# A change to a kernel

A Trainium2 kernel in raw Bass. Each change is traced through the code before it is run; then its result is given, and at the end why.

## The inputs

From the reference program:

~~~python
D_MODEL = 1024
BATCH = 1
SEQ = 1024
DEPTH = 1
N_HEADS_ATTN = 8
N_KV_GROUPS = 2
HEADS_PER_GROUP = N_HEADS_ATTN // N_KV_GROUPS
HEAD_DIM = 64
ATTN_WIDTH = N_HEADS_ATTN * HEAD_DIM
KV_WIDTH = N_KV_GROUPS * HEAD_DIM
CMP_BLOCK = 32
CMP_STRIDE = 16
CMP_HIDDEN = 2 * HEAD_DIM
SEL_BLOCK = 64
N_SEL = 16
WINDOW = 512
SEL_QCHUNK = 32
WIN_QBLOCK = 128
ROPE_THETA = 10000.0
FORCE_SCORE = 1.0e4
MASK_VALUE = -1.0e30
SSM_WIDTH = 256
SSM_GROUP = 16
SSM_GROUPS = SSM_WIDTH // SSM_GROUP
SSM_STATE = 64
DT_MIN = 0.001
DT_MAX = 0.1
NORM_EPS = 1e-6
N_BRANCHES = 2
IN_SPLITS = (ATTN_WIDTH, 6 * KV_WIDTH, 3 * N_HEADS_ATTN, ATTN_WIDTH,
             SSM_WIDTH, SSM_WIDTH, N_BRANCHES * D_MODEL)
IN_WIDTH = sum(IN_SPLITS)
IN_OFFSETS = tuple(int(v) for v in np.cumsum(IN_SPLITS)[:-1])
kernel_name = "hybrid_nsa_s5_gated_block"
~~~

The reference program's inputs, by name, type and shape:

~~~text
x: float32 [1, 1024, 1024]
c: float32 [1, 1024]
w_ada: float32 [1, 1024, 3072]
b_ada: float32 [1, 3072]
norm_gain: float32 [1, 1024]
w_in: float32 [1, 1024, 4376]
pe_cmp_k: float32 [1, 32, 64]
w_cmp_k1: float32 [1, 2048, 128]
b_cmp_k1: float32 [1, 128]
w_cmp_k2: float32 [1, 128, 64]
pe_cmp_v: float32 [1, 32, 64]
w_cmp_v1: float32 [1, 2048, 128]
b_cmp_v1: float32 [1, 128]
w_cmp_v2: float32 [1, 128, 64]
lam_re: float32 [1, 16, 64]
lam_im: float32 [1, 16, 64]
log_dt: float32 [1, 16]
b_re: float32 [1, 16, 64, 16]
b_im: float32 [1, 16, 64, 16]
c_re: float32 [1, 16, 16, 64]
c_im: float32 [1, 16, 16, 64]
d_skip: float32 [1, 256]
w_glu: float32 [1, 256, 512]
w_proj_attn: float32 [1, 512, 1024]
w_proj_ssm: float32 [1, 256, 1024]
w_out: float32 [1, 1024, 1024]
final_gain: float32 [1024]
~~~

## The kernel

This version passes the check below. Parts that the changes do not touch are left out, as marked.

~~~python
import math
import numpy as np
import concourse.bass as bass
from concourse import mybir
P = 128
SEQ = 1024
D_MODEL = 1024
KT = D_MODEL // P
ST = SEQ // P
HALF = 512
NC_HALF = SEQ // HALF
HEADS, GROUPS, HD = 8, 2, 64
HPG = HEADS // GROUPS
CMP_BLOCK, CMP_STRIDE = 32, 16
NCMP = (SEQ - CMP_BLOCK) // CMP_STRIDE + 1
PAIRS = CMP_BLOCK // 2
CMP_HIDDEN = 2 * HD
WIN_TILES = 512 // P
EPS = 1e-6
MASK = -1.0e30
MAX_FLOOR = -1.0e29
TINY = 1.0e-30
SG, SC, SS = 16, 16, 64
SW = SG * SC
SSM_T = SG // 2
CH = 8
NCH = SEQ // CH
IN_W = 4376
COL_Q, COL_KV, COL_GATE, COL_U, COL_ZS, COL_MA, COL_MS = 0, 512, 1280, 1816, 2072, 2328, 3352
NGATE = 3 * HEADS
ROUND = 1.5 * 2.0 ** 23
TWO_PI_1, TWO_PI_2, TWO_PI_3 = 6.28125, 0.0019350051879882812, 3.019915981956753e-07
SIN_2PI = 6.2831845
VW = HD + 2
PROWS = 56
CHUNKS = [(COL_U, 256), (COL_ZS, 256), (COL_Q, 256), (COL_Q + 256, 256), (COL_KV, 256),
          (COL_GATE, 280), (COL_KV + 256, 256), (COL_KV + 512, 256), (COL_GATE + 280, 256)]
U_, ZS_, Q0_, Q1_, KC_, Z0_, KS_, KW_, Z1_ = range(9)
CW = 280
R_H = 16544
R_K = R_H + 65536
R_V = R_K + 32768
R_Q = R_V + 8448
R_Z = R_Q + 16384
R_O = R_Z + 16384
R_W = R_O + 8192
R_C = R_W + 5 * CW * 4 * KT
# ... lines 48 to 69 left out
    def __init__(self, eng, sem):
        self.eng, self.sem, self.n = eng, sem, 0
    def mark(self, ins):
        self.n += 1
        ins.then_inc(self.sem, 1)
    def wait(self):
        self.eng.wait_ge(self.sem, self.n)
    def link(self, ins):
        self.mark(ins)
        self.wait()
def head_units():
    units = []
    for c in range(NC_HALF):
        units.append((0, c, 0, c * HALF, (c + 1) * HALF, False, False))
    for c in range(NC_HALF):
        for j in range(4 * c + 4):
            q0 = max(P * j, HALF * c)
            units.append((1, c, j, q0, HALF * (c + 1), P * j >= HALF * c, False))
    for c in range(NC_HALF):
        order = range(4) if c == 0 else (3, 0, 1, 2, 4, 5, 6, 7)
        for j in order:
            q0, q1 = max(P * j, HALF * c), min(P * (j + WIN_TILES + 1), HALF * (c + 1))
            last = j + WIN_TILES
            units.append((2, c, j, q0, q1, P * j >= HALF * c, HALF * c <= P * last < HALF * (c + 1)))
    return units
LAG = 3
SPARE_ACC = (1, 5)
def opening_plan():
    def pair(i):
        return [("MX", 0, i), ("MW", 0, i)]
    plan = [("GS",), ("Z", 0, 0, KT), ("KT", 2 * ST - 2), ("KT", 2 * ST - 1), ("PL", 0), ("Z", 1, 0, KT), ("MQ", 0, 0),
            ("MQ", 0, 1), ("PQ", 1)]
    for i in range(ST):
        plan += pair(i) + [("Z", 2 + i // 2, 4 * (i % 2), 4 * (i % 2) + 4)]
    plan += [("MC", 0, p) for p in range(4)]
    plan += [("Z", 6, 0, KT), ("MM", 0, 0), ("Z", 7, 0, KT), ("MM", 0, 1), ("PL", 1)]
    return plan
def attention_plan():
    units = head_units()
    nu = len(units)
    plan = opening_plan()
    last_of = {}
    for u, t in enumerate(units):
        last_of[(t[0], t[1])] = u
    closes = {u: k for k, u in enumerate(sorted(last_of.values()))}
    pending = []
    total = HEADS * nu
    for e in range(total + LAG + 4):
        h, u = divmod(e, nu)
        more = h + 1 < HEADS and e < total
        if e < total:
            plan.append(("S", e))
        due = [n for t, n in pending if t == e - 1]
        maxima = more and 3 <= u < 3 + 2 * ST and u % 2 == 1
        if maxima:
            i = (u - 3) // 2
            plan += [("ND", n, part) for n in due for part in (2, 3)]
            plan += [("MX", h + 1, i), ("MW", h + 1, i)]
        v = e - LAG
        if 0 <= v < total:
            plan.append(("V", v))
            if v % nu in closes:
                k = closes[v % nu]
                pending.append((e + {0: 3, 1: 4}.get(k, 2), 6 * (v // nu) + k))
        if more and u in (0, 1):
            plan.append(("MQ", h + 1, u))
        if more and u in (21, 25):
            plan.append(("MM", h + 1, (u - 21) // 4))
        if more and u == 2 and h >= 1:
            plan.append(("PL", h + 1))
        norm = [n for t, n in pending if t == e]
        plan += [("N", n) for n in norm]
        parts = [[("ND", n, 0), ("ND", n, 1)] for n in norm]
        parts += [[("ND", n, 2), ("ND", n, 3)] for n in due if not maxima]
        if more and u in (18, 19):
            parts += [[("MC", h + 1, 2 * (u - 18)), ("MC", h + 1, 2 * (u - 18) + 1)]]
        for group in zip(*parts):
            plan += group
        if more and u == 19 and h + 2 < HEADS:
            plan.append(("PQ", h + 2))
    plan.insert(plan.index(("V", total - LAG)) + 1, ("SD",))
    assert pending[-1][0] + 1 < total + LAG + 4 and len(pending) == 6 * HEADS
    b7_after, n = {}, 0
    for step in plan:
        n += step[0] == "MM" or (step[0] == "MQ" and step[1] > 0) or (step[0] == "ND" and step[2] == 3)
        b7_after[step] = n
    return units, plan, b7_after
def build(nc, x, c, w_ada, b_ada, norm_gain, w_in, pe_cmp_k, w_cmp_k1, b_cmp_k1, w_cmp_k2,
          pe_cmp_v, w_cmp_v1, b_cmp_v1, w_cmp_v2, lam_re, lam_im, log_dt, b_re, b_im,
          c_re, c_im, d_skip, w_glu, w_proj_attn, w_proj_ssm, w_out, final_gain,
          t_rope, t_ident, t_masks, t_cmpq, t_cmpt, t_ramp, t_aug, out, stop_after=None):
    F, R, B = mybir.dt.float32, mybir.dt.float32r, mybir.dt.bfloat16
    ALU, ACT, AX = mybir.AluOpType, mybir.ActivationFunctionType, mybir.AxisListType
    def at(name, shape, dt, offset):
        return nc.alloc_sbuf_tensor_at(name, shape, dt, offset=offset)
    def f(ap):
        return ap.bitcast(F)
# ... lines 167 to 186 left out
    def w_parts(w):
        if w == KW_:
            return kwhi, kwlo
        if w == Z1_:
            return z1hi, z1lo
        return whi[w % 2], wlo[w % 2]
    def w_raw(w):
        return z1raw if w == Z1_ else wraw
# ... lines 195 to 197 left out
    def const(name, shape, dt, size=4):
        n = size * int(np.prod(shape[1:]))
        t = at(name, shape, dt, top[0])
        top[0] += (n + 31) // 32 * 32
        return t
# ... lines 203 to 284 left out
    NPT = 4
# ... lines 286 to 291 left out
    NW = 12
# ... lines 293 to 303 left out
    gstage = at("gstage", [P, HALF], F, R_W + 12288)
    gacc = at("gacc", [P, D_MODEL], F, R_C)
    ohi = at("ohi", [P, KT, D_MODEL], R, R_H)
    olo = at("olo", [P, KT, D_MODEL], R, R_H + 32768)
# ... lines 308 to 316 left out
    def out_weights(k):
        return (ohi_first[:, k, :], olo_first[:, k, :]) if k < 2 else (ohi[:, k, :], olo[:, k, :])
# ... lines 319 to 322 left out
    bank = [nc.alloc_psum_tensor(f"bank{i}", [P, HALF], F) for i in range(2)]
    slc_max = nc.alloc_psum_tensor("slc_max", [P, SEQ], F)
    win_max = nc.alloc_psum_tensor("win_max", [P, SEQ], F)
    bank += [slc_max[:, 0:HALF], slc_max[:, HALF:SEQ], win_max[:, 0:HALF], win_max[:, HALF:SEQ]]
    bank += [nc.alloc_psum_tensor(f"bank{i}", [P, HALF], F) for i in (6, 7)]
    bank = [b[:, :] for b in bank]
    def max_no(h, i):
        return ST * h + i
    names = {}
    def sem(name):
        names[name] = nc.alloc_semaphore(name)
        return names[name]
    units, plan, b7_after = attention_plan()
    NU = len(units)
    def acc_bank(n):
        return slc_max[:, HALF:SEQ] if n % 6 in SPARE_ACC else bank[6]
# ... lines 339 to 351 left out
    s_ch_d, s_ch_a, s_ch_p = sem("s_ch_d"), sem("s_ch_a"), sem("s_ch_p")
    s_masks = sem("s_masks")
    s_one = {}
    def once(name):
        if name not in s_one:
            s_one[name] = sem("s_" + name)
        return s_one[name]
    UU = 4
# ... lines 360 to 365 left out
    NH = KT + 1
    SUM_BANK = (2, 1, 4, 5)
    COLUMN_BANK = (0, 6, 7, 6)
    def h_parts(k):
        return [slice(0, HALF), slice(HALF, SEQ)] if k == 0 else [slice(0, SEQ)]
    def read_count(table, n):
        return sum(1 for w, _ in unit_list[:n] if table[w])
    def unit_bank(n):
        w, i = unit_list[n]
        if w == U_:
            return bank[i]
        if w == Z1_:
            return bank[(6, 3, 6, 1, 6, 1, 6, 1)[i]]
        return bank[4 + (n - UU) % 4]
    FILLS = (["klag"] * 4 + ["gt"] * 4 + ["bu"] * 4 + ["y"] * 4 + ["yt"] * 4
# ... lines 381 to 384 left out
    KC_ORDER = [("P", KC_, 0), ("P", KC_, 1), ("P", KC_, 2), ("y",), ("P", KC_, 3), ("yt", 0), ("yt", 1), ("P", KC_, 4),
# ... lines 386 to 389 left out
    KC_READS = [step for step in KC_ORDER if step != ("P", KC_, 4)]
    KC_READS.insert(KC_READS.index(("kc", 3)) + 1, ("P", KC_, 4))
    ATT_BANK = (0, 1, 5, 6, 3, 7, 0, 1)
    def key_fill(m):
        return first["ks"] + m if m < ST else first["kw"] + m - ST
    C_RE, C_IM = c_re[0], c_im[0]
    ud = nc.dram_tensor("ud", (SW, CH, NCH), F, kind="Internal").ap()
    with nc.Block() as block:
        @block.sync
        def _(sp):
            ada_view = w_ada[0, :, 0:2048].rearrange("(a q p) (m j f) -> a j m p q f", a=2, q=4, m=2, j=4)
            def load_ada(j):
                for a_ in range(2):
                    for m in range(2):
                        sp.dma_start(ada[:, a_, j, :, m, :], ada_view[a_, j, m]).then_inc(s_blk[j], 16)
            def load_x(i):
                sp.dma_start(xs[:, i, :], x[0, P * i:P * i + P, :]).then_inc(s_x[i], 16)
            w_view = w_in[0].rearrange("(k p) n -> p k n", p=P)
            def load_w(w):
                c0, n = CHUNKS[w]
                sp.dma_start(w_raw(w)[:, :, 0:n], w_view[:, :, c0:c0 + n]).then_inc(s_raw, 16)
# ... lines 411 to 461 left out
            def slot_parts(n):
                nb, kind = divmod(n, 2)
                gate = COL_MA if kind == 0 else COL_MS
                proj = w_proj_attn if kind == 0 else w_proj_ssm
                kp = 4 if kind == 0 else 2
                return nb, gate, proj, kp
# ... lines 468 to 486 left out
            sp.wait_ge(once("merged"), 2 * KT)
            sp.wait_ge(once("dgate"), 4 * KT)
            sp.dma_start(gbias[:, :], b_ada[0:1, 2048:3072].to_broadcast([P, D_MODEL])).then_inc(once("gbias"), 16)
            sp.dma_start(fgb[:, :], final_gain.rearrange("(a n) -> a n", a=1).to_broadcast([P, D_MODEL]))\
# ... lines 491 to 499 left out
            for hf in range(2):
                s = slice(HALF * hf, HALF * hf + HALF)
                sp.wait_ge(once("y"), ST + hf)
                sp.dma_start(out[0, P * (ST - 1):P * ST, s], yr[(ST - 1) % 2][:, s]).then_inc(once("out1"), 16)
# ... lines 504 to 506 left out
        def _(pool):
            ch = Chain(pool, s_ch_p)
            def tt(o, a, b, op):
                return nc.gpsimd.tensor_tensor(o, a, b, op)
# ... lines 511 to 516 left out
            for gp in range(2):
                half = slice(SS * gp, SS * gp + SS)
                for dst, src in ((bb[0], b_re), (bb[1], b_im)):
                    pool.dma_start(dst[half, :, :], src[0].rearrange("(t g) s c -> g s t c", g=2)[gp], **sl)\
# ... lines 521 to 538 left out
            J = [P, SSM_T, 9]
# ... lines 540 to 573 left out
            def pw_rev(q):
                return pw[:, q, :, 7::-1].unsqueeze(3).to_broadcast(G4)
            def bb4(q):
                return bbar[q][:, :, :].unsqueeze(2).to_broadcast(G4)
# ... lines 578 to 586 left out
            def pw9(q):
                return pw[:, q, :, :].unsqueeze(3).to_broadcast(C4)
            def ct4(q):
                return ct[q][:, :, :].unsqueeze(2).to_broadcast(C4)
# ... lines 591 to 613 left out
            pool.wait_ge(once("lags"), 1)
            pool.wait_ge(once("efn"), 2)
            ch.link(tt(ecos[:, :, :], ecos[:, :, :], ecos[:, :, :], ALU.mult))
            nc.gpsimd.tensor_scalar(ecos[:, :, :], ecos[:, :, :], -2.0, 1.0, ALU.mult, ALU.add)\
                .then_inc(once("ecos"), 1)
            def split_w(w):
                n = CHUNKS[w][1]
                pool.wait_ge(s_whi, w + 1)
                tt(wlo[w % 2][:, :, 0:n], wraw[:, :, 0:n], f(whi[w % 2][:, :, 0:n]), ALU.subtract).then_inc(s_wlo, 1)
            pool.wait_ge(once("rot"), 1)
            split_w(5)
            for n in range(4):
                nb, cc = divmod(n, 2)
                pool.wait_ge(once("glusig"), n + 1)
                v = so[:, nb, cc * HALF:(cc + 1) * HALF]
                tt(v, v, sg[:, :], ALU.mult).then_inc(once("glugate"), 1)
            split_w(6)
            pool.wait_ge(once("cmpdone"), GROUPS)
            for b in range(2):
                ch.link(nc.gpsimd.memset(f(vhi[b][:, :, :, HD:VW]), 1.0))
                nc.gpsimd.tensor_copy(k2[b][HD:P, :, :],
                                      aug[HD:P, b + 1:b + 2].unsqueeze(1).to_broadcast([HD, GROUPS, SEQ]))\
                    .then_inc(once("k2aug"), 1)
                pool.wait_ge(once("k2aug"), b + 1)
            n_dup = n_low = n_sum = 0
            for step in [("PQ", 0)] + plan:
                if step[0] == "PQ":
                    if n_low:
                        pool.wait_ge(once("plo_cmp"), n_low)
                    if n_sum:
                        pool.wait_ge(once("norm"), n_sum)
                    n_dup += 1
                    pool.wait_ge(once("qhi"), step[1] + 1)
                    nc.gpsimd.tensor_copy(qc1[:, :, 1, :], f(qc1[:, :, 0, :])).then_inc(once("qdup"), 1)
                elif step[0] == "S" and units[step[1] % NU][0] == 0:
                    e = step[1]
                    pool.wait_ge(once("qdup"), n_dup)
# ... lines 651 to 656 left out
                    tt(phi[e % NPT][HD:P, :], pt[e % NPT][HD:P, :], f(phi[e % NPT][HD:P, :]), ALU.subtract)\
                        .then_inc(once("plo_cmp"), 1)
                elif step[0] == "ND" and step[2] == 3 and step[1] % 6 >= 2:
                    n = step[1]
                    h, r = divmod(n, 6)
# ... lines 662 to 669 left out
                    tt(dst, dst, otmp[:, :, :], ALU.add).then_inc(once("norm"), 1)
                    if r >= 4 and h < HEADS - 2:
                        pool.wait_ge(once("norm"), n_sum)
                        tt(dst, dst, zs[:, 4 * cc:4 * cc + 4, HD * h:HD * h + HD], ALU.mult).then_inc(once("az"), 1)
                        pool.wait_ge(once("az"), 2 * h + cc + 1)
            pool.wait_ge(once("norm"), 4 * HEADS)
            for n in range(2 * KT):
                k, hf = divmod(n, 2)
                dst = gacc[:, HALF * hf:HALF * hf + HALF]
                if n > 0:
                    ch.wait()
# ... lines 681 to 685 left out
                else:
# ... lines 687 to 689 left out
                    if n < 2 * KT - 1:
                        ch.mark(ins)
            ins.then_inc(once("gacc"), 1)
        @block.scalar
        def _(act):
            ch = Chain(act, s_ch_a)
            def a(o, i, fn=ACT.Copy, **kw):
                return nc.scalar.activation(o, i, fn, **kw)
# ... lines 698 to 722 left out
            def split_w(w):
                n = CHUNKS[w][1]
                act.wait_ge(s_raw, 16 * (w + 1))
                if w >= 2:
                    act.wait_ge(s_unit, unit_no[(w - 1, 0)])
                a(w_parts(w)[0][:, :, 0:n], w_raw(w)[:, :, 0:n]).then_inc(s_whi, 1)
            def modulation_rows(j):
                act.wait_ge(s_mod, j + 1)
                if j >= 2:
                    act.wait_ge(once("mcol"), j - 1)
                a(mrow[j % 2][:, :, :], bank[SUM_BANK[j]].rearrange("p (m f) -> p m f", m=4)).then_inc(once("mrow"), 1)
            def h_high(k):
                for m, cols in enumerate(h_parts(k)):
                    act.wait_ge(s_h32, m + 1 if k == 0 else k + 2)
                    a(ht_hi[:, k, cols], xt[:, k, cols]).then_inc(s_hhi, 1)
            def fill(n):
                act.wait_ge(s_tr, n + 1)
                return bank[n % 2]
# ... lines 741 to 777 left out
            def query_tile(w, i):
                n = unit_no[(w, i)]
                act.wait_ge(s_unit, n + 1)
                a(qa[:, 2 * (w - Q0_):2 * (w - Q0_) + 2, i, :], unit_bank(n)[:, 0:256].rearrange("p (b d) -> p b d", b=2))\
                    .then_inc(s_eva, 1)
# ... lines 783 to 821 left out
            def gelu_rows(q):
                ctile, jh = divmod(q, 2)
                bk = fill(first["yt"] + q)
                a(yt[:, ctile, :].rearrange("p (n j) -> p j n", j=CH)[:, 4 * jh:4 * jh + 4, :],
                  bk.rearrange("p (j n) -> p j n", j=4), ACT.Gelu_apprx_tanh).then_inc(s_trf, 1)
            def kc_values(i):
                n = unit_no[(KC_, i)]
                act.wait_ge(s_evd, read_count(reads_d, n + 1))
                if i >= 4:
                    act.wait_ge(s_tr, first["kc"] + 4)
                src = unit_bank(n)[:, P:2 * P].rearrange("p (g d) -> p g d", g=GROUPS)
                a(catc[i % 4][:, 1, :, :, :], src.unsqueeze(2).to_broadcast([P, GROUPS, 2, HD])).then_inc(s_eva, 1)
            def token_rows(m):
                hf, q = divmod(m, 4)
                bk = fill(first["kc"] + m)
                r, g = divmod(q, 2)
                a(t2[0:HD, r, g, hf * HALF:(hf + 1) * HALF], bk[0:HD, :]).then_inc(once("t2a"), 1)
            def glu_gate(n):
                act.wait_ge(once("glu"), 2 * n + 1)
                if n >= 1:
                    act.wait_ge(once("glugate"), n)
                a(sg[:, :], bank[2], ACT.Sigmoid).then_inc(once("glusig"), 1)
            def z_tile(i):
                if i == 5:
                    split_w(KS_)
                n = unit_no[(Z0_, i)]
                act.wait_ge(s_unit, n + 1)
                act.wait_ge(s_evd, read_count(reads_d, n + 1))
                if i == 0:
                    act.wait_ge(once("gluo"), 4)
                if i == 4:
                    act.wait_ge(s_tr, first["kc"] + 8)
                a(zs[:, i, 0:256], unit_bank(n)[:, NGATE:NGATE + 256], ACT.Silu).then_inc(s_eva, 1)
            for step in KC_READS:
                if step[0] == "P" and step[1] == KC_:
                    kc_values(step[2])
                elif step[0] == "yt":
# ... lines 859 to 871 left out
            def key_high(m):
                bk = fill(key_fill(m))
                b, i = divmod(m, ST)
                a(k1[b][:, :, P * i:P * i + P], bk[:, 0:2 * P].rearrange("p (g s) -> p g s", g=GROUPS))\
                    .then_inc(once("k1"), 1)
            def attention_step(step):
                if step[0] == "Z" and step[3] < KT:
                    return
                elif step[0] == "Z":
# ... lines 881 to 888 left out
                elif step[0] == "PQ":
# ... lines 890 to 900 left out
                    a(qc1[:, :, 0, :], v, scale=1.0 / math.sqrt(HD)).then_inc(once("qhi"), 1)
                elif step[0] == "MQ" and step[1] == 0:
                    hf = step[2]
                    bk = fill(first["q"] + hf)
                    act.wait_ge(s_trf, first["q"] + hf)
                    a(q1[0][:, hf * HALF:(hf + 1) * HALF], bk).then_inc(s_trf, 1)
                elif step[0] == "MQ":
                    h, hf = step[1:]
                    act.wait_ge(once("qt"), 2 * h + hf - 1)
                    a(q1[h % 2][:, hf * HALF:(hf + 1) * HALF], bank[7]).then_inc(once("b7"), 1)
                elif step[0] == "MM":
                    h, hf = step[1:]
                    act.wait_ge(once("mt"), 2 * h + hf + 1)
# ... lines 914 to 935 left out
            for m in range(2 * ST):
                if m == ST + 4:
                    split_w(Z1_)
                act.wait_ge(once("krot"), m + 1)
                if m >= 2:
                    act.wait_ge(s_tr, key_fill(m - 2) + 1)
# ... lines 942 to 945 left out
            attention_step(("PQ", 0))
            for step in plan:
                attention_step(step)
            def split_d(n):
                rows = KT + (4 if n % 2 == 0 else 2)
                act.wait_ge(once(f"draw{n % 2}"), 32 * (n // 2 + 1))
                if n >= 2:
                    act.wait_ge(once("dgate"), 2 * (n - 1))
                    act.wait_ge(once("dproj"), 2 * (n - 1))
                a(dhi[n % 2][:, 0:rows, :], draw[n % 2][:, 0:rows, :]).then_inc(once("dhi"), 1)
            for n in range(8):
                b, hf = divmod(n, 2)
                act.wait_ge(once("att"), n + 1)
                if n == 0:
                    act.wait_ge(once("azl"), 2)
                a(at_hi[:, b, hf * HALF:(hf + 1) * HALF], bank[ATT_BANK[n]]).then_inc(once("athi"), 1)
            for r in range(2):
                a(so_hi[:, r, :], so[:, r, :]).then_inc(once("sohi"), 1)
            split_d(1)
            def split_m(i, k0=0, k1_=KT):
                a(mhi[i % 2][:, k0:k1_, :], mt[:, k0:k1_, P * i:P * i + P]).then_inc(once("mhi"), 1)
            def split_o(k):
                act.wait_ge(s_blk[k], 80 if k < 4 else 16)
                a(out_weights(k)[0], oraw[:, k, :]).then_inc(once("ohi"), 1)
            for nb in range(KT):
                for kind in range(2):
                    for cc in range(NC_HALF):
                        m = 4 * nb + 2 * kind + cc
                        act.wait_ge(once("dgate"), m + 1)
                        if m >= 1:
                            act.wait_ge(once("dmul"), m)
                        a(dsig[:, :], bank[2 * ((m + 1) % 4)], ACT.Sigmoid).then_inc(once("dsig"), 1)
                    if 2 * nb + kind + 2 < 2 * KT:
                        split_d(2 * nb + kind + 2)
                    elif kind == 0:
                        act.wait_ge(once("dproj"), 4 * KT)
                        act.wait_ge(once("merged"), 2 * KT - 2)
                        split_m(0, 0, KT - 1)
                        for k in range(2):
                            split_o(k)
            act.wait_ge(once("dgate"), 4 * KT)
            for k in range(2, KT):
                split_o(k)
                if k == 3:
                    act.wait_ge(once("merged"), 2 * KT)
                    split_m(0, KT - 1, KT)
            for i in range(ST):
                if i + 1 < ST:
                    if i >= 1:
                        act.wait_ge(once("ounit"), 2 * i)
                    split_m(i + 1)
                if i < ST - 1:
                    act.wait_ge(once("res"), i + 1)
                    if i >= 1:
                        act.wait_ge(once("osq"), i)
                    a(ojunk[:, :], yr[i % 2][:, :], ACT.Square, accum_out=oss[:, 0, i:i + 1]).then_inc(once("osq"), 1)
                else:
                    for hf in range(2):
                        s = slice(HALF * hf, HALF * hf + HALF)
                        act.wait_ge(once("res"), ST + hf)
                        act.wait_ge(once("osq"), i + hf)
                        a(ojunk[:, s], yr[i % 2][:, s], ACT.Square, accum_out=(oss[:, 0, i:i + 1], olast[:, 0:1])[hf])\
# ... lines 1008 to 1011 left out
        def _(dve):
            ch = Chain(dve, s_ch_d)
            V = nc.vector
            def tt(o, a, b, op):
                return V.tensor_tensor(o, a, b, op)
# ... lines 1017 to 1021 left out
            def scaled_tokens(b):
                four = slice(4 * b, 4 * b + 4)
                dve.wait_ge(s_sq, 4 * b + 4)
                V.tensor_scalar(ss[:, four], ss[:, four], 1.0 / D_MODEL, EPS, ALU.mult, ALU.add).then_inc(s_var, 1)
                dve.wait_ge(s_sd, b + 1)
                V.reciprocal(rs[:, four], rs[:, four]).then_inc(s_rs, 1)
                dve.wait_ge(s_rs, b + 1)
                for i in range(4 * b, 4 * b + 4):
                    V.tensor_scalar(xs[:, i, :], xs[:, i, :], rs[:, i:i + 1], None, ALU.mult).then_inc(s_xn, 1)
            def turned_tokens(b, k):
                n = KT * b + k
                dve.wait_ge(s_xtr, n + 1)
                V.tensor_copy(xt[:, k, b * HALF:(b + 1) * HALF], bank[4 + n % 4]).then_inc(once("xtd"), 1)
# ... lines 1035 to 1043 left out
            def first_weights_low(half):
                ks = slice(4 * half, 4 * half + 4)
                dve.wait_ge(s_whi, 1)
                tt(wlo[0][:, ks, 0:256], wraw[:, ks, 0:256], f(whi[0][:, ks, 0:256]), ALU.subtract)\
                    .then_inc(once("wlo0") if half == 0 else s_wlo, 1)
            def modulation(j):
                dve.wait_ge(once("mcol"), j + 1)
                if j >= 1:
                    dve.wait_ge(once("modc"), j)
                parts = bank[COLUMN_BANK[j]].rearrange("p (m k q r) -> p m k q r", m=2, k=2, q=4)[:, :, :, :, 0]
                two = slice(2 * j, 2 * j + 2)
                mk = modc[:, :].rearrange("p (m k) -> p m k", m=2)[:, :, two]
                ch.link(V.tensor_reduce(mpart[:, :, :], parts, AX.X, ALU.add))
                ch.link(tt(mk, mpart[:, :, :], bcol.rearrange("p (m k) -> p m k", m=2)[:, :, two], ALU.add))
                V.scalar_tensor_tensor(out=g1[:, two], in0=modc[:, KT + 2 * j:KT + 2 * j + 2], scalar=1.0, in1=gcol[:, two],
                                       op0=ALU.add, op1=ALU.mult).then_inc(once("modc"), 1)
                dve.wait_ge(once("modc"), j + 1)
            def h_scaled(k):
                for cols in h_parts(k):
                    V.tensor_scalar(xt[:, k, cols], xt[:, k, cols], g1[:, k:k + 1], modc[:, k:k + 1], ALU.mult, ALU.add)\
                        .then_inc(s_h32, 1)
            dve.wait_ge(once("xta"), 8)
            def h_lo(k):
                for m, cols in enumerate(h_parts(k)):
                    dve.wait_ge(s_hhi, m + 1 if k == 0 else k + 2)
                    tt(ht_lo[:, k, cols], xt[:, k, cols], f(ht_hi[:, k, cols]), ALU.subtract).then_inc(s_hlo, 1)
            def split_w(w):
                n = CHUNKS[w][1]
                dve.wait_ge(s_whi, w + 1)
                hi, lo = w_parts(w)
                tt(lo[:, :, 0:n], w_raw(w)[:, :, 0:n], f(hi[:, :, 0:n]), ALU.subtract).then_inc(s_wlo, 1)
# ... lines 1075 to 1099 left out
            def rotate(src, i, width, last_read=True):
# ... lines 1101 to 1111 left out
                else:
                    ch.mark(ins)
            def rotate_queries(b, tiles):
                t0 = tiles.start
                dve.wait_ge(s_eva, read_count(reads_a, unit_no[(Q0_ + b // 2, tiles.stop - 1)] + 1))
                for h in range(2):
                    v = qa[:, b, tiles, HD * h:HD * h + HD].rearrange("p i (a d) -> p i a d", a=2)
                    a1 = rt1[:, :].rearrange("p (i a d) -> p i a d", i=4, a=2)
                    a2 = rt2[:, :].rearrange("p (i a d) -> p i a d", i=4, a=2)
                    cv = rope[:, tiles, 0, :].rearrange("p i (a d) -> p i a d", a=2)
                    sv = rope[:, tiles, 1, :].rearrange("p i (a d) -> p i a d", a=2)
                    n = 4 * b + 2 * (t0 // 4) + h
                    if n >= 1:
                        dve.wait_ge(once("qrot"), n)
                    ch.mark(tt(a1, v, cv, ALU.mult))
                    ch.link(tt(a2, v[:, :, ::-1, :], sv, ALU.mult))
                    tt(v, a1, a2, ALU.add).then_inc(once("qrot"), 1)
# ... lines 1129 to 1149 left out
            for hf in range(2):
                rotate_queries(0, slice(4 * hf, 4 * hf + 4))
            dve.wait_ge(s_trf, first["bu"] + 4)
            dve.wait_ge(once("ecos"), 1)
# ... lines 1154 to 1175 left out
            def next_rows(m):
                hf, q = divmod(m, 4)
                fl = first["kc"] + m
                r, g = divmod(q, 2)
                dve.wait_ge(s_tr, fl + 1)
                dve.wait_ge(once("t2a"), m + 1)
                lo = hf * HALF
                s0 = 1 if hf == 0 else 0
                V.tensor_copy(t2[HD:P, r, g, lo + s0 - 1:lo + HALF - 1], bank[fl % 2][HD:P, s0:HALF])\
                    .then_inc(s_trf, 1)
            def glu_product(n):
                nb, cc = divmod(n, 2)
                dve.wait_ge(once("glu"), 2 * n + 2)
                dve.wait_ge(once("glugate"), n + 1)
                v = so[:, nb, cc * HALF:(cc + 1) * HALF]
                tt(v, bank[3], v, ALU.mult).then_inc(once("gluo"), 1)
            def position_sums(n):
                r, half = divmod(n, 2)
                if n == 0:
                    dve.wait_ge(once("cmpw"), 16 * 8)
                    dve.wait_ge(once("kcat"), ST)
                    dve.wait_ge(s_tr, first["kc"] + 8)
                else:
                    dve.wait_ge(once("pesum"), n)
                ms = slice(half * PAIRS // 2, (half + 1) * PAIRS // 2)
                ch.link(tt(pprod[:, :, :], w1[r][:, ms, :].rearrange("p m n -> p n m"),
                           pec[r][:, ms].unsqueeze(1).to_broadcast([P, CMP_HIDDEN, PAIRS // 2]), ALU.mult))
                V.tensor_reduce(psum_[r][half], pprod[:, :, :], AX.X, ALU.add).then_inc(once("pesum"), 1)
            def gate_columns(i):
                n = unit_no[(Z0_, i)]
                dve.wait_ge(s_unit, n + 1)
                V.tensor_copy(gates[:, i, :], unit_bank(n)[:, 0:NGATE]).then_inc(s_evd, 1)
                if i == 0:
                    dve.wait_ge(once("kcat"), ST)
                if i < 3:
                    for hf in range(2):
                        rotate_queries(i + 1, slice(4 * hf, 4 * hf + 4))
                if i == 4:
                    dve.wait_ge(once("qrot"), 2 * ST)
                if i >= 4:
                    position_sums(i - 4)
            for step in KC_READS:
                if step[0] == "P" and step[1] == KC_:
                    kc_keys(step[2])
                elif step[0] == "glu":
                    glu_product(step[1])
                elif step[0] == "kc":
                    next_rows(step[1])
                elif step[0] == "P":
                    gate_columns(step[2])
            for r in range(2):
                dve.wait_ge(once("pe"), 2)
                tt(hb[:, r:r + 1], bank[2][:, r:r + 1], b1c[r][:, :], ALU.add).then_inc(once("hbias"), 1)
            V.tensor_copy(w2d[:, :, :], w2[0][:, :].unsqueeze(1).to_broadcast([P, 2, HD])).then_inc(once("w2d"), 1)
            def compressed_keys_values():
# ... lines 1231 to 1246 left out
                for r0 in (0, HD):
                    rows = slice(r0, r0 + NCMP)
                    for g in range(GROUPS):
                        ch.mark(V.tensor_copy(vchi[rows, g, 0:HD], bank[3][rows, HD * g:HD * g + HD]))
# ... lines 1251 to 1255 left out
            def weights_low(e):
                br, n = units[e % NU][0], units[e % NU][4] - units[e % NU][3]
                w, wh = pt[e % NPT], phi[e % NPT]
                if br == 0:
                    return
                dve.wait_ge(once("exp"), 2 * e + 2)
                tt(plo[e % NPT][:, 0:n], w[:, 0:n], f(wh[:, 0:n]), ALU.subtract).then_inc(once("plo"), 1)
            def attention_step(step):
                if step[0] == "KT":
                    key_rows(step[1])
                elif step[0] == "PL":
                    h = step[1]
                    dve.wait_ge(once("qhi"), h + 1)
# ... lines 1269 to 1272 left out
                    V.scalar_tensor_tensor(out=qc2[:, :, 0:HD], in0=v, scalar=1.0 / math.sqrt(HD),
                                           in1=f(qc1[:, :, 0, :]), op0=ALU.mult, op1=ALU.subtract)\
                        .then_inc(once("qlo"), 1)
                elif step[0] == "S" and step[1] >= 1:
                    weights_low(step[1] - 1)
                elif step[0] == "V" and step[1] == HEADS * NU - LAG:
                    weights_low(HEADS * NU - 1)
                elif step[0] == "SD":
# ... lines 1281 to 1339 left out
            def key_rows(m):
                b, i = divmod(m, ST)
                fl = key_fill(m)
                dve.wait_ge(s_tr, fl + 1)
                dve.wait_ge(once("k1"), m + 1)
                V.tensor_copy(k2[b][0:HD, :, P * i:P * i + P],
                              bank[fl % 2][0:HD, 0:2 * P].rearrange("p (g s) -> p g s", g=GROUPS))\
                    .then_inc(s_trf, 1)
            for m in range(2 * ST):
# ... lines 1349 to 1360 left out
                ch.link(V.tensor_copy(vhi[b][:, i, :, 0:HD], vsrc))
                tt(rt1[:, 0:P], rt1[:, 0:P], rt2[:, 0:P], ALU.add).then_inc(once("krot"), 1)
                tt(vlo[b][:, i, :, :], vsrc, f(vhi[b][:, i, :, 0:HD]), ALU.subtract).then_inc(s_evd, 1)
                dve.wait_ge(once("krot"), m + 1)
                dve.wait_ge(once("khi"), m + 1)
                kc_ = kcat[m % 2]
# ... lines 1367 to 1370 left out
                if m == 2:
                    compressed_keys_values()
            for step in plan:
                attention_step(step)
            def split_d(n):
                rows = KT + (4 if n % 2 == 0 else 2)
                dve.wait_ge(once("dhi"), n + 1)
                tt(dlo[n % 2][:, 0:rows, :], draw[n % 2][:, 0:rows, :], f(dhi[n % 2][:, 0:rows, :]), ALU.subtract)\
                    .then_inc(once("dlo"), 1)
# ... lines 1380 to 1390 left out
                dve.wait_ge(once("sohi"), r + 1)
                tt(so_lo[:, r, :], so[:, r, :], f(so_hi[:, r, :]), ALU.subtract).then_inc(once("sosplit"), 1)
            split_d(1)
            def split_m(i, no, k0=0, k1_=KT):
                dve.wait_ge(once("mhi"), no)
                tt(mlo[i % 2][:, k0:k1_, :], mt[:, k0:k1_, P * i:P * i + P], f(mhi[i % 2][:, k0:k1_, :]), ALU.subtract)\
                    .then_inc(once("mlo"), 1)
            def split_o(k):
                dve.wait_ge(once("ohi"), k + 1)
                oh, ol = out_weights(k)
                tt(ol, oraw[:, k, :], f(oh), ALU.subtract).then_inc(once("olo"), 1)
            for nb in range(KT):
                for kind in range(2):
                    for cc in range(NC_HALF):
                        m = 4 * nb + 2 * kind + cc
                        dve.wait_ge(once("dsig"), m + 1)
                        dve.wait_ge(once("dproj"), m + 1)
                        dst = mt[:, nb, cc * HALF:(cc + 1) * HALF]
                        if kind == 0:
                            tt(dst, bank[2 * ((m + 1) % 4) + 1], dsig[:, :], ALU.mult).then_inc(once("dmul"), 1)
                        else:
                            tt(dtm[:, :], bank[2 * ((m + 1) % 4) + 1], dsig[:, :], ALU.mult).then_inc(once("dmul"), 1)
                            dve.wait_ge(once("dmul"), m + 1)
                            tt(dst, dst, dtm[:, :], ALU.add).then_inc(once("merged"), 1)
                            dve.wait_ge(once("merged"), 2 * nb + cc + 1)
                    if 2 * nb + kind + 2 < 2 * KT:
                        split_d(2 * nb + kind + 2)
                    elif kind == 0:
                        dve.wait_ge(once("dproj"), 4 * KT)
                        split_m(0, 1, 0, KT - 1)
                        for k in range(2):
                            split_o(k)
            for k in range(2, KT):
                split_o(k)
                if k == 3:
                    split_m(0, 2, KT - 1, KT)
            dve.wait_ge(once("gps"), 1)
            dve.wait_ge(once("gbias"), 16)
            for hf in range(2):
                s = slice(HALF * hf, HALF * hf + HALF)
                ch.mark(tt(gateb[:, s], bank[6 + hf], gbias[:, s], ALU.add))
            ch.wait()
            dve.wait_ge(once("fgb"), 16)
            for i in range(ST):
                if i + 1 < ST:
                    split_m(i + 1, i + 3)
                dve.wait_ge(once(f"xr{i % 2}"), 16 * (i // 2 + 1))
                if i >= 2:
                    dve.wait_ge(once(f"out{i % 2}"), 16 * (i // 2))
                y = yr[i % 2]
                for hf in range(2):
                    s = slice(HALF * hf, HALF * hf + HALF)
                    dve.wait_ge(once("ounit"), 2 * i + hf + 1)
                    tt(y[:, s], bank[2 + 2 * (i % 2) + hf], gateb[:, s], ALU.mult).then_inc(once("oread"), 1)
                    if i == ST - 1:
                        dve.wait_ge(once("oread"), 2 * i + hf + 1)
                        tt(y[:, s], y[:, s], xr[i % 2][:, s], ALU.add).then_inc(once("res"), 1)
                        if hf == 0:
                            dve.wait_ge(once("osq"), i + 1)
                            ch.link(V.tensor_scalar(olast[:, 1:2], oss[:, 0, i:i + 1], 1.0 / D_MODEL, EPS, ALU.mult, ALU.add))
                if i < ST - 1:
                    dve.wait_ge(once("oread"), 2 * i + 2)
                    tt(y[:, :], y[:, :], xr[i % 2][:, :], ALU.add).then_inc(once("res"), 1)
# ... lines 1454 to 1461 left out
                ch.link(V.reciprocal(oss[:, 2, i:i + 1], oss[:, 2, i:i + 1]))
                for s in ([slice(0, D_MODEL)] if i < ST - 1 else [slice(0, HALF), slice(HALF, D_MODEL)]):
                    V.scalar_tensor_tensor(out=y[:, s], in0=y[:, s], scalar=oss[:, 2, i:i + 1], in1=fgb[:, s],
                                           op0=ALU.mult, op1=ALU.mult).then_inc(once("y"), 1)
        @block.tensor
        def _(pe):
            T = nc.tensor
            def mm(o, l, r, start, stop, **kw):
                return T.matmul(o, l, r, start=start, stop=stop, **kw)
            def tr(o, i, rows=P):
                return T.transpose(o, i, ident[0:rows, 0:rows])
            def three(o, parts, start=True, stop=True, **kw):
                n = 3 * len(parts)
                m = 0
                for lh, ll, rh, rl in parts:
                    for l, r in ((lh, rh), (lh, rl), (ll, rh)):
                        ins = mm(o, l, r, start and m == 0, stop and m == n - 1, **kw)
                        m += 1
                return ins
# ... lines 1481 to 1493 left out
            def modulation_columns(j):
                pe.wait_ge(once("mrow"), j + 1)
                if j >= 1:
                    pe.wait_ge(once("xtd"), 8)
                    pe.wait_ge(once("modc"), j)
                for m in range(4):
                    ins = tr(bank[COLUMN_BANK[j]][:, P * m:P * m + P], mrow[j % 2][:, m, :])
                ins.then_inc(once("mcol"), 1)
# ... lines 1502 to 1517 left out
            def bank_free(n):
                m = n - 4
                if m < UU:
                    return
                if read_count(reads_d, m + 1):
                    pe.wait_ge(s_evd, read_count(reads_d, m + 1))
                pe.wait_ge(s_eva, read_count(reads_a, m + 1))
            def fill_free(n):
                if n >= 2:
                    pe.wait_ge(s_trf, n - 1)
# ... lines 1528 to 1537 left out
            def state_input(k, cc):
# ... lines 1539 to 1542 left out
                else:
                    pe.wait_ge(s_hlo, k + 2)
                if k == 0 and cc == 1:
                    pe.wait_ge(once("mrow"), 2)
                    pe.wait_ge(once("ctev"), 2)
                for ct_ in range(2):
                    i = 2 * ct_ + cc
                    cs, ts = slice(P * ct_, P * ct_ + P), slice(cc * HALF, (cc + 1) * HALF)
                    parts = ((whi[0], ht_hi), (whi[0], ht_lo), (wlo[0], ht_hi))
                    for m, (l, r) in enumerate(parts):
                        ins = mm(unit_bank(i), l[:, k, cs], r[:, k, ts], k == 0 and m == 0, k == KT - 1 and m == 2)
                return ins
            for k in range(KT):
# ... lines 1556 to 1562 left out
            def project(w, tiles=range(ST)):
# ... lines 1564 to 1566 left out
                for i in tiles:
                    n = unit_no[(w, i)]
                    bank_free(n)
                    if w == ZS_:
                        nb, cc = divmod(i, 2)
                        cs, ts = slice(P * nb, P * nb + P), slice(cc * HALF, (cc + 1) * HALF)
                        ins = three(unit_bank(n), [(wh[:, k, cs], wl[:, k, cs], ht_hi[:, k, ts], ht_lo[:, k, ts])
                                                   for k in range(KT)])
                    else:
                        width, ts = CHUNKS[w][1], slice(P * i, P * i + P)
                        ins = three(unit_bank(n)[:, 0:width],
                                    [(ht_hi[:, k, ts], ht_lo[:, k, ts], wh[:, k, 0:width], wl[:, k, 0:width])
                                     for k in range(KT)])
                    ins.then_inc(s_unit, 1)
            def project_last(i, k0, k1_):
# ... lines 1582 to 1590 left out
                else:
                    pe.wait_ge(s_eva, read_count(reads_a, n - 1))
                ts = slice(P * i, P * i + P)
                ins = three(unit_bank(n)[:, 0:256],
                            [(ht_hi[:, k, ts], ht_lo[:, k, ts], z1hi[:, k, :], z1lo[:, k, :])
# ... lines 1596 to 1602 left out
            for th in range(2):
                for m in range(4):
                    t = 4 * th + m
                    for r in range(2):
                        for gp in range(2):
                            s = slice(SS * gp, SS * gp + SS)
                            ins = mm(bank[2 * th + gp][0:SC, P * m:P * m + P], bbar[r][s, t, :],
                                     cp[r][s, t, 0:CH, :].rearrange("p j c -> p (j c)"), r == 0, r == 1)
# ... lines 1611 to 1650 left out
            def lag_transposes(q):
                ctile, jh = divmod(q, 2)
                n = first["yt"] + q
                if q == 0:
                    pe.wait_ge(s_trf, first["y"] + 4)
                fill_free(n)
                for m in range(4):
                    ins = tr(bank[n % 2][:, P * m:P * m + P], ytok[:, 4 * jh + m, P * ctile:P * ctile + P])
                ins.then_inc(s_tr, 1)
# ... lines 1660 to 1672 left out
            def token_transposes(m):
                hf, q = divmod(m, 4)
                n = first["kc"] + m
                if q == 0:
                    pe.wait_ge(once("kcat"), 4 * (hf + 1))
                    pe.wait_ge(s_eva, read_count(reads_a, unit_no[(KC_, 4 * hf + 3)] + 1))
                fill_free(n)
                r, g = divmod(q, 2)
                for t in range(4):
                    ins = tr(bank[n % 2][:, P * t:P * t + P],
                             catc[t][:, r, g, :, :].rearrange("p a d -> p (a d)"))
                ins.then_inc(s_tr, 1)
# ... lines 1685 to 1710 left out
            def compressed_keys_values():
                pe.wait_ge(once("hbias"), 2)
                pe.wait_ge(once("w2d"), 1)
                pe.wait_ge(once("hidev"), 1)
                mm(bank[2][:, 2:2 + GROUPS * NCMP], w2d[:, :, :].rearrange("p a d -> p (a d)"), hid[0][:, :],
                   True, True).then_inc(once("kcps"), 1)
                pe.wait_ge(once("hidev"), 2)
                for r0 in (0, HD):
                    for g in range(GROUPS):
                        ins = mm(bank[3][r0:r0 + NCMP, HD * g:HD * g + HD], hid[1][:, NCMP * g:NCMP * g + NCMP],
                                 w2[1][:, :], True, True)
                ins.then_inc(once("vcps"), 1)
# ... lines 1723 to 1867 left out
            def key_transposes(m):
                n = key_fill(m)
                pe.wait_ge(once("klo"), m + 1)
                if m < 2:
                    pe.wait_ge(once("hidev"), 2)
                else:
                    fill_free(n)
                for g in range(GROUPS):
                    ins = tr(bank[n % 2][:, P * g:P * g + P],
                             f(kcat[m % 2][:, g, :, :]).rearrange("p a d -> p (a d)"))
                ins.then_inc(s_tr, 1)
# ... lines 1879 to 1884 left out
            def gate_weights(n):
                return (dhi_first if n == 0 else dhi[n % 2]), dlo[n % 2]
            def project_part(n):
                wh, wl = gate_weights(n)
                bh, bl, kp = (at_hi, at_lo, 4) if n % 2 == 0 else (so_hi, so_lo, 2)
                for cc in range(NC_HALF):
                    m = 2 * n + cc
                    ts = slice(cc * HALF, (cc + 1) * HALF)
                    if m >= 4:
                        pe.wait_ge(once("dmul"), m - 3)
                    three(bank[2 * ((m + 1) % 4) + 1],
                          [(wh[:, KT + k, :], wl[:, KT + k, :], bh[:, k, ts], bl[:, k, ts])
                           for k in range(kp)]).then_inc(once("dproj"), 1)
            def gate_part(n, cc):
                wh, wl = gate_weights(n)
                m = 2 * n + cc
                ts = slice(cc * HALF, (cc + 1) * HALF)
                three(bank[2 * ((m + 1) % 4)],
                      [(wh[:, k, :], wl[:, k, :], ht_hi[:, k, ts], ht_lo[:, k, ts])
                       for k in range(KT)]).then_inc(once("dgate"), 1)
            def result_transposes(n):
                b, hf = divmod(n, 2)
# ... lines 1907 to 1946 left out
            def gate_sums():
                pe.wait_ge(once("gacc"), 1)
                pe.wait_ge(once("dmul"), 4 * KT - 1)
                for hf in range(2):
                    ins = mm(bank[6 + hf], onesq[:, :], gacc[:, HALF * hf:HALF * hf + HALF], True, True)
                ins.then_inc(once("gps"), 1)
# ... lines 1953 to 1977 left out
_INS = ["x", "c", "w_ada", "b_ada", "norm_gain", "w_in", "pe_cmp_k", "w_cmp_k1", "b_cmp_k1", "w_cmp_k2",
        "pe_cmp_v", "w_cmp_v1", "b_cmp_v1", "w_cmp_v2", "lam_re", "lam_im", "log_dt", "b_re", "b_im",
        "c_re", "c_im", "d_skip", "w_glu", "w_proj_attn", "w_proj_ssm", "w_out", "final_gain"]
def kernel(**inputs):
# ... lines 1982 to 1985 left out
    for name, a in list(((n, inputs[n]) for n in _INS)) + list(shape_tables().items()):
        a = np.ascontiguousarray(a)
        arrays[f"in_{name}"] = a
        args[name] = nc.dram_tensor(f"in_{name}", a.shape, mybir.dt.from_np(a.dtype), kind="ExternalInput").ap()
    out = nc.dram_tensor("out", (1, SEQ, D_MODEL), mybir.dt.float32, kind="ExternalOutput").ap()
# ... lines 1991 to 1994 left out
~~~

## The check

Each version is built for the chip and then run in the instruction-level simulator with its race detector on. The run must end, and the outputs must be finite and agree with the reference within bounds. A version can fail by a data race, a semaphore race, a deadlock, NaN or inf, wrong values, a read of memory that it has not written, or a refusal by the build. The simulator fills memory that was never written with NaN and refuses most reads of bytes that still belong to an earlier tile.

## Change 1, to the kernel above

~~~diff
--- before.py
+++ after.py
@@ -100,9 +100,9 @@
     plan = [("GS",), ("Z", 0, 0, KT), ("KT", 2 * ST - 2), ("KT", 2 * ST - 1), ("PL", 0), ("Z", 1, 0, KT), ("MQ", 0, 0),
             ("MQ", 0, 1), ("PQ", 1)]
     for i in range(ST):
-        plan += pair(i) + [("Z", 2 + i // 2, 4 * (i % 2), 4 * (i % 2) + 4)]
+        plan += [("Z", 2 + i // 2, 4 * (i % 2), 4 * (i % 2) + 4)] + pair(i)
     plan += [("MC", 0, p) for p in range(4)]
-    plan += [("Z", 6, 0, KT), ("MM", 0, 0), ("Z", 7, 0, KT), ("MM", 0, 1), ("PL", 1)]
+    plan += [("Z", 6, 0, KT), ("MM", 0, 0), ("Z", 7, 0, 4), ("MM", 0, 1), ("Z", 7, 4, KT), ("MQ", 1, 0), ("PL", 1)]
     return plan
 def attention_plan():
     units = head_units()
@@ -131,7 +131,7 @@
             if v % nu in closes:
                 k = closes[v % nu]
                 pending.append((e + {0: 3, 1: 4}.get(k, 2), 6 * (v // nu) + k))
-        if more and u in (0, 1):
+        if more and u in (0, 1) and (h, u) != (0, 0):
             plan.append(("MQ", h + 1, u))
         if more and u in (21, 25):
             plan.append(("MM", h + 1, (u - 21) // 4))
@@ -629,6 +629,7 @@
                 tt(v, v, sg[:, :], ALU.mult).then_inc(once("glugate"), 1)
             split_w(6)
             pool.wait_ge(once("cmpdone"), GROUPS)
+            pool.wait_ge(once("krot"), 2 * ST)
             for b in range(2):
                 ch.link(nc.gpsimd.memset(f(vhi[b][:, :, :, HD:VW]), 1.0))
                 nc.gpsimd.tensor_copy(k2[b][HD:P, :, :],
@@ -972,6 +973,8 @@
                     for cc in range(NC_HALF):
                         m = 4 * nb + 2 * kind + cc
                         act.wait_ge(once("dgate"), m + 1)
+                        if m == 4 * KT - 1:
+                            split_o(2)
                         if m >= 1:
                             act.wait_ge(once("dmul"), m)
                         a(dsig[:, :], bank[2 * ((m + 1) % 4)], ACT.Sigmoid).then_inc(once("dsig"), 1)
@@ -983,10 +986,9 @@
                         split_m(0, 0, KT - 1)
                         for k in range(2):
                             split_o(k)
-            act.wait_ge(once("dgate"), 4 * KT)
-            for k in range(2, KT):
+            for k in range(3, KT):
                 split_o(k)
-                if k == 3:
+                if k == 5:
                     act.wait_ge(once("merged"), 2 * KT)
                     split_m(0, KT - 1, KT)
             for i in range(ST):
@@ -1207,9 +1209,8 @@
                 V.tensor_copy(gates[:, i, :], unit_bank(n)[:, 0:NGATE]).then_inc(s_evd, 1)
                 if i == 0:
                     dve.wait_ge(once("kcat"), ST)
-                if i < 3:
-                    for hf in range(2):
-                        rotate_queries(i + 1, slice(4 * hf, 4 * hf + 4))
+                for r in {0: (2,), 1: (3,), 2: (4, 5), 3: (6, 7)}.get(i, ()):
+                    rotate_queries(r // 2, slice(4 * (r % 2), 4 * (r % 2) + 4))
                 if i == 4:
                     dve.wait_ge(once("qrot"), 2 * ST)
                 if i >= 4:
@@ -1406,11 +1407,16 @@
                         dve.wait_ge(once("dsig"), m + 1)
                         dve.wait_ge(once("dproj"), m + 1)
                         dst = mt[:, nb, cc * HALF:(cc + 1) * HALF]
+                        if m == 4 * KT - 1:
+                            split_o(2)
                         if kind == 0:
                             tt(dst, bank[2 * ((m + 1) % 4) + 1], dsig[:, :], ALU.mult).then_inc(once("dmul"), 1)
                         else:
                             tt(dtm[:, :], bank[2 * ((m + 1) % 4) + 1], dsig[:, :], ALU.mult).then_inc(once("dmul"), 1)
                             dve.wait_ge(once("dmul"), m + 1)
+                            if m == 4 * KT - 1:
+                                split_o(3)
+                                split_o(4)
                             tt(dst, dst, dtm[:, :], ALU.add).then_inc(once("merged"), 1)
                             dve.wait_ge(once("merged"), 2 * nb + cc + 1)
                     if 2 * nb + kind + 2 < 2 * KT:
@@ -1420,10 +1426,12 @@
                         split_m(0, 1, 0, KT - 1)
                         for k in range(2):
                             split_o(k)
-            for k in range(2, KT):
+            for k in range(5, KT):
                 split_o(k)
-                if k == 3:
+                if k == 5:
                     split_m(0, 2, KT - 1, KT)
+            dve.wait_ge(once("gacc"), 1)
+            split_m(1, 3)
             dve.wait_ge(once("gps"), 1)
             dve.wait_ge(once("gbias"), 16)
             for hf in range(2):
@@ -1432,7 +1440,7 @@
             ch.wait()
             dve.wait_ge(once("fgb"), 16)
             for i in range(ST):
-                if i + 1 < ST:
+                if 1 <= i < ST - 1:
                     split_m(i + 1, i + 3)
                 dve.wait_ge(once(f"xr{i % 2}"), 16 * (i // 2 + 1))
                 if i >= 2:
~~~

### Trace

1. Hunks in order.
 - `opening_plan`: each `Z` half-tile moves ahead of `pair(i)`. Tile 7 is split in two around `("MM", 0, 1)`, and `("MQ", 1, 0)` enters before `("PL", 1)`. Banks 1, 6, 7, `slc_max` and `win_max`; semaphores `s_unit`, `s_eva`, `b7`, `qt`.
 - `attention_plan`: `MQ` is skipped at (h,u) = (0,0).
 - Pool: a new wait `krot >= 2 * ST` before the `vhi` memset and the `k2` copy.
 - ACT: `split_o(2)` at m = 31, the loop from 3, the last `split_m(0, ...)` piece at k == 5, and the `dgate` wait removed.
 - DVE: the query rotations are redistributed over i = 0..3.
 - DVE: `split_o(2)`, `(3)` and `(4)` go inside m = 31, and the later loop starts at 5.
 - DVE: `split_m(1, 3)` moves ahead of the `gps` wait behind `gacc >= 1`, and the unit loop splits only for 1 <= i < ST - 1.

2. Z before `pair`. `unit_bank` gives Z1_ tiles banks (6,3,6,1,6,1,6,1). Tiles 2 to 5 use 6,1,6,1. The only Z1_ tile in `slc_max` is tile 1 (bank 3), which still precedes all pairs. A printed branch of `project_last` waits `s_eva` for `read_count(reads_a, n - 1)`, which covers the tile two back. First trip: tile 2's first half, then `pair(0)`. Middle trip, i = 3: the second half of tile 3 comes before `pair(3)`. Last, i = 7: the second half of tile 5, then `pair(7)`.
 Could two engines now see opposite orders? PE, ACT and DVE all walk the same `plan`, and ACT's `if step[0] == "Z" and step[3] < KT: return` skips first halves. An evacuation therefore follows its own tile in both queues, with no new cycle.

3. Tile 7 split. Does `("MM", 0, 1)` between the halves disturb the accumulation? Tile 7 lies in bank 1, and `MM` is counted by `b7_after`, the bank 7 counter. The Trainium skill's PSUM page says a first matmul clears bits over its own 2 KiB bank and written quadrants only, so a bank 7 write leaves bank 1's sum alone. `("Z", 7, 4, KT)` keeps step[3] equal to KT, so ACT evacuates once. Splitting at 4 is the form already used for tiles 2 to 5; the body of `project_last` is partly left out.

4. `("MQ", 1, 0)` early. Is it emitted exactly once? The opening emits it. At e = 0 the new condition drops it, and at e = 1 `("MQ", 1, 1)` is still appended. ACT waits `qt >= 2*h + hf - 1`: 1 for (1,0), 2 for (1,1). That matches the order in the plan. `b7_after` counts MM(0,0) = 1, MM(0,1) = 2, MQ(1,0) = 3, MQ(1,1) = 4, rebuilt from the plan, so no stale number remains.

5. Is its source ready, and may it run before `("PL", 1)`? `("PQ", 1)` comes earlier in the plan. ACT writes `qc1[:, :, 0, :]`, and Pool duplicates it after `qhi >= 2` with `n_low` and `n_sum` both 0. For later heads the plan places `MQ(h+1, 0/1)` at u = 0, 1 and `PL(h+1)` at u = 2, so `MQ` does not consume what `PL` writes to `qc2`. `PL(1)` still follows `MM(0, 1)`. `q1[1]` is a different buffer from the `q1[0]` that head 0 reads. PE's own waits for `MQ` are left out.

6. Pool's `krot` wait. Can 16 be reached without Pool? DVE's loop `for m in range(2 * ST)` makes one printed increment per m: 1 at m = 0, 8 at m = 7, 16 at m = 15. Apart from the one in `ch.link`, its printed waits are `krot` and `khi`. `khi` comes from ACT, which waits `krot` and `s_tr`, and those transposes wait `klo` and fills. Pool's weight splits, 5 and 6, both precede the new wait. `k2aug` is produced after it and concerns rows HD:P, while `key_rows` writes rows 0:HD. The bodies at 1349 to 1360 and `compressed_keys_values` are partly left out, but no printed line makes the key loop wait on a later Pool event.

7. Query rotations. The map gives r = 2; 3; 4,5; 6,7, so b,t0 runs (1,0), (1,4), (2,0), (2,4), (3,0), (3,4). With `n = 4 * b + 2 * (t0 // 4) + h` the waits are `qrot` 4,5; 6,7; 8..11; 12..15: sequential with one increment each, after 0..3 from `rotate_queries(0, ...)`. At i = 3 the count ends at 16, and `qrot >= 2 * ST` at i = 4 is met before `position_sums(0)`.
 Could `rt1` collide with other work now interleaved? `gate_columns(0)` waits `kcat` ST first. The printed `next_rows` and `glu_product` touch `t2` and `so`. Each rotation waits for the previous add before rewriting `rt1`, so the scratch stays ordered.

8. The m = 31 changes, memory first. `ohi` starts at R_H and `olo` 32768 bytes later. At 4096 bytes per k they fill the 65536 bytes up to R_K, the region of the `ht` halves by size. ACT's `split_o(2)` sits after `act.wait_ge(once("dgate"), 32)`, so the last `gate_part` has finished reading `ht_hi` and `ht_lo`. That same wait covers the deleted post-loop wait. DVE writes `olo` for k = 2 only after `ohi >= 3`, hence after that point too.

9. The m = 31 changes, deadlock.
 - ACT: `dgate` 32, `split_o(2)` (ohi 3), `dmul >= 31`, dsig 32, then `split_o(3)`, `(4)`, `(5)`, then `merged >= 16`.
 - DVE: `dsig` 32, `dproj` 32, `split_o(2)`, dmul 32, `split_o(3)` needing ohi 4, `split_o(4)` needing ohi 5, then merged 16.
 ACT reaches ohi 5 and 6 before it needs merged 16, because the last piece moved from k == 3 to k == 5. With the old position DVE's `split_o(4)` would have blocked; here it does not. DVE then takes `split_o(5)` and `split_m(0, 2, ...)` with `mhi` 2. The increments of `ohi`, `olo`, `mhi` and `mlo` stay in order.
 The `oraw` loads and their waits are partly hidden. Later, SP waits `merged` 16 before the `gbias` load; whether an `oraw` load stands behind a wait of that kind cannot be read.

10. `split_m(1, 3)`. ACT's third `mhi` comes at i = 0 with no `ounit` wait, after its own `merged` wait, so `mhi >= 3` is reachable. `mt` columns P:2P are complete by merged 16. DVE numbers then run 4 at i = 1 through 9 at i = 6, so no tile is repeated or missed. For i = 1, `mhi` 4 follows `ounit >= 2`, which protects `mlo[0]`.

11. Does `mlo[1]` overwrite something still live? Four waits no longer precede it: `gps`, `gbias`, `ch.wait()` and `fgb`. The new `gacc >= 1` follows Pool's last use of `gstage` and its completed sum. `gacc` itself (R_C, 4096 bytes) is read later by `gate_sums`, so an overlap with `mlo[1]` would be a race. The address of `mlo` is left out, so neither can be shown. The wait on `gacc` fits an alias with the Pool staging at R_W + 12288. `gacc` was already required by `gps`, and `gate_sums` waits only for `gacc` and `dmul >= 31`, so no cycle appears.

12. Weighing. Counts, bank use and the cross-engine order at m = 31 all close on printed lines. The riskiest new access is DVE's early write of `mlo[1]`, ordered by `dve.wait_ge(once("gacc"), 1)` and `mhi >= 3`. A hidden alias there, or a hidden `oraw` guard, is the remaining way to fail, as a race or a hang. The forecast is a pass.

Verdict before the run: it passes the check (chance of passing: 77 in 100).

### Result

The version passed the check. It also gave the right result on a Trainium2 chip.

## Why change 1 passed

A near version failed with a data race:

~~~text
RaceCondition: Single-core race (core 0)
WRITE(mlo1_210) without proper synchronization with prior op READ(gstage_202) which is Pool instruction #214, but this WRITE is only synchronized with Pool instructions through #168.
Prior Instruction I-995 :  PL TensorTensor wait:S[s_ch_p]>=83 out=[dt.float32@gacc_203_set+512:[[1024, 128], [1, 512]]] in=[dt.float32@gacc_203_set+512:[[1024, 128], [1, 512]], dt.float32@gstage_202_set:[[512, 128], [1, 512]]] op=AluOpType.add  update:S[s_gacc]++1
[cut]
~~~

From that version to this one:

~~~diff
--- before.py
+++ after.py
@@ -1431,4 +1431,5 @@
                 if k == 5:
                     split_m(0, 2, KT - 1, KT)
+            dve.wait_ge(once("gacc"), 1)
             split_m(1, 3)
             dve.wait_ge(once("gps"), 1)
~~~

The place most exposed was DVE's `split_m(1, 3)`, moved ahead of `dve.wait_ge(once("gps"), 1)`. It writes `mlo[1]`, and the near version's message shows that this write meets Pool's read of `gstage`: "WRITE(mlo1_210) without proper synchronization with prior op READ(gstage_202)". The two share SBUF bytes; `gstage` is placed at `R_W + 12288`, while the address of `mlo` is not printed.

Before the change `split_m(i + 1, i + 3)` at i = 0 stood behind the `gps` wait. PE's `gate_sums` starts with `pe.wait_ge(once("gacc"), 1)` and raises `gps` afterwards, so `gps` carried Pool's completion to DVE. The move drops that chain.

The one differing line, `dve.wait_ge(once("gacc"), 1)`, restores it. The prior instruction named is the Pool add that reads `gstage`, accumulates into `gacc` and carries `update:S[s_gacc]++1`: the very increment the new wait needs. Without it DVE was ordered only with Pool instructions through #168, and the read was #214.

The rule comes from the message and the code, and agrees with the Trainium skill's overview: engines run independently and only semaphores order them. That the early write would corrupt a chip run is not run.

The trace in hindsight. Step 11 decided it: it asked what the lost `gps` wait had protected and named the staging buffer at `R_W + 12288` and the `gacc` wait. The alias it could only suspect is confirmed by the near version's message. Its statement that `gacc` was already required by `gps` holds, by `gate_sums`.

The pass settles, for the simulator, its other doubt, an overlap of `mlo[1]` with `gacc`, and the hidden `oraw` guards of step 9. Steps 3, 5, 6, 9 and 11 rested partly on left-out lines: `project_last`, PE's waits for `MQ`, the key-loop body, the loads, and the address of `mlo`.

Recounted: `qrot` 4 to 15, `ohi` 3 before `dsig` 32, `b7_after` 1 to 4.

To carry over. When a write is moved ahead of a semaphore wait, list every engine whose completion that wait carried indirectly, and check that buffers placed by hand at shared SBUF offsets are still released by a wait that covers their last reader, directly or through another engine.
